# A change to a kernel

A Trainium2 kernel in raw Bass. Each change is traced through the code before it is run; then its result is given, and at the end why.

## The inputs

From the reference program:

~~~python
D_MODEL = 1024
BATCH = 1
SEQ = 512
DEPTH = 2
N_MIXERS = 2
N_HGRN_LAYERS = (DEPTH + 1) // 2
N_ATTN_LAYERS = DEPTH // 2
HGRN_EXPAND = 128
HGRN_HEADS = D_MODEL // HGRN_EXPAND
HGRN_KEY_DIM = HGRN_EXPAND
HGRN_VAL_DIM = D_MODEL // HGRN_HEADS
HGRN_QK_WIDTH = HGRN_HEADS * HGRN_KEY_DIM
HGRN_V_WIDTH = HGRN_HEADS * HGRN_VAL_DIM
HGRN_IN_WIDTH = 2 * HGRN_QK_WIDTH + 2 * HGRN_V_WIDTH
HGRN_CHUNK = 64
ATTN_HEAD_DIM = 128
DILATED_GROUPS = ((128, 1), (512, 4), (2048, 16))
HEADS_PER_GROUP = 4
N_GROUPS = len(DILATED_GROUPS)
ATTN_HEADS = HEADS_PER_GROUP * N_GROUPS
ATTN_WIDTH = ATTN_HEADS * ATTN_HEAD_DIM
ROPE_THETA = 10000.0
D_FF = ((8 * D_MODEL // 3 + 255) // 256) * 256
NORM_EPS = 1e-6
DEPTH_2 = 1
D_RNN = D_MODEL
RG_HEADS = 4
RG_BLOCK = D_RNN // RG_HEADS
RG_C = 8.0
CONV4_WIDTH = 4
D_CONV = D_MODEL
CONV3_WIDTH = 3
D_FF_2 = ((8 * D_MODEL + 3 * 256 - 1) // (3 * 256)) * 256
PLE_DIM = 256
EPS = 1e-6
W_IN = sum(IN_SPLITS)
_drawn_inputs = setup_inputs
def setup_inputs(seed=0):
    out = dict(first_inputs(seed))
    for name, value in second_inputs(seed + 1).items():
        if name != "x":
            out[name + "_2"] = value
    return out
def setup_inputs(seed=0):
    import zlib
    import numpy as np
    out = dict(_drawn_inputs(seed))
    spreads = {}
    factors = {'hgrn_out_norm': 3.08,
     'b_rg_r_2': 61.482,
     'b_rg_i_2': 32.893,
     'g_ple_2': 7.301,
     'norm_ffn': 3.586,
     'attn_w_qkv': 3.229,
     'attn_w_out': 3.226}
    for name, (base, spread) in spreads.items():
        noise = np.random.default_rng([zlib.crc32(name.encode()), seed]).standard_normal(out[name].shape)
        drawn = base * np.exp(spread * noise) if base else spread * noise
        out[name] = __import__('jax').numpy.asarray(drawn.astype(out[name].dtype))
    for name, factor in factors.items():
        out[name] = (out[name] * factor).astype(out[name].dtype)
    return out
~~~

## The kernel

This version passes the check below. Parts that the changes do not touch are left out, as marked.

~~~python
from contextlib import ExitStack
import itertools
import numpy as np
import concourse.bass as bass
from concourse import mybir
F32 = mybir.dt.float32
F32R = mybir.dt.float32r
U8 = mybir.dt.uint8
ALU = mybir.AluOpType
# ... lines 10 to 15 stand in the diff
DFF = 2816
FT = DFF // P
TT = S // P
HG = 8
AH = 12
GH = 4
# ... lines 22 to 25 left out
CUT = 32
LEVELS = (64, 32, 16, 8, 4, 2, 1)
EPS = 1e-6
ATT_SCALE = 128 ** -0.5
MASKED = -1e30
RG_C = 8.0
V_NORM = 0
# ... lines 33 to 64 left out
SQ0 = [KC * m for m in range(5)] + [KC * (m + 1) for m in range(5, 8)]
GAIN = [V_NORM + KC * m for m in range(5)] + [V_NORM + KC * (m + 1) for m in range(5, 8)]
TWIN = 4
HALVED = 4
WARM = 10
def splits_before(m):
    return m - 1 + (m > TWIN)
PAN = panel_plan()
GRP = group_plan()
# ... lines 74 to 96 left out
        self.eng, self.sem, self.base, self.k, self.i, self.per = eng, sem, 0, 0, None, 0
    def now(self):
        return self.base + self.k if self.i is None else self.per * self.i + (self.base + self.k)
    def step(self, ins):
        ins.then_inc(self.sem, 1)
        self.k += 1
    def settle(self):
        self.eng.wait_ge(self.sem, self.now())
    def link(self, ins):
        self.step(ins)
        self.settle()
# ... lines 108 to 112 left out
        self.base += self.per * n
        self.k, self.i = 0, None
# ... lines 115 to 120 stand in the diff
        def sb(name, shape, dt=F32):
            return ctx.enter_context(nc.sbuf_tensor(name, shape, dt))
        def sem(name):
            return ctx.enter_context(nc.semaphore(name))
        h = sb("h", [P, KC, S])
        raw = sb("raw", [P, 2, PANEL])
        w_hi = sb("w_hi", [P, 2, PANEL], F32R)
        w_lo = sb("w_lo", [P, 2, PANEL], F32R)
        sq = sb("sq", [P, 2, S])
        region = {"un": (nc.sbuf_base + 31) // 32 * 32, "sq": (nc.sbuf_base + 31) // 32 * 32 - 2 * UNIT}
        un = sb("un", [P, 2, S])
        ssq = sb("ssq", [P, S])
        region["ssq2"] = (nc.sbuf_base + 31) // 32 * 32
        ssq2 = sb("ssq2", [P, S])
        rstd2 = sb("rstd2", [P, S])
        rstd = sb("rstd", [P, S])
        rcol = sb("rcol", [P, 2 * TT])
        ones_r = sb("ones_r", [P, P], F32R)
        ones = ones_r[:].bitcast(F32)
        ident = sb("ident", [P, P])
        vecs = sb("vecs", [P, V_ALL])
        eps = sb("eps", [P, 1])
        lb = sb("lb", [P, 6, KC])
        spl = sb("spl", [P, 6, KC])
        lmask = sb("lmask", [P, len(LEVELS) + 1, P], U8)
# ... lines 146 to 156 stand in the diff
        sb("region_a", [P, 2 * FT * S])
        def place(name, where, unit, shape, dt=F32):
            return nc.alloc_sbuf_tensor_at(name, shape, dt, offset=region[where] + int(unit * UNIT))
        u_hi = place("u_hi", "u", 0, [P, KC, S], F32R)
        u_lo = place("u_lo", "u", KC, [P, KC, S], F32R)
# ... lines 162 to 171 left out
        gate = place("gate", "a", 36, [P, 4, S])
# ... lines 173 to 193 left out
        erow = place("erow", "a", 12, [GH, 3, S])
        fac = place("fac", "a", 36, [P, 3, S], F32R)
        trow = place("trow", "a", 39, [GH, S])
# ... lines 197 to 209 left out
        sum_hi = [place(f"sum_hi{a}", where, 0, [P, S], F32R) for a, where in enumerate(("sq", "un"))]
        sum_lo = [place(f"sum_lo{a}", where, 1, [P, S], F32R) for a, where in enumerate(("sq", "un"))]
# ... lines 212 to 215 left out
        PB = [ctx.enter_context(nc.psum_tensor(f"bank{i}", [P, S], F32)) for i in range(8)]
# ... lines 217 to 235 left out
        dve_chain = sem("dve_chain")
        masks_ready = sem("masks_ready")
# ... lines 238 to 243 stand in the diff
        columns_done = sem("columns_done")
        columns_scaled = sem("columns_scaled")
        rstd_ready = sem("rstd_ready")
# ... lines 247 to 257 left out
        u_ready = sem("u_ready")
# ... lines 259 to 298 left out
        max_ready = sem("max_ready")
# ... lines 300 to 309 left out
        sums_ready = sem("sums_ready")
        lrows_done = sem("lrows_done")
# ... lines 312 to 317 stand in the diff
        sel_ready = sem("sel_ready")
        fac_ready = sem("fac_ready")
# ... lines 320 to 345 left out
        kept_upper = sem("kept_upper")
        kept_lower = sem("kept_lower")
# ... lines 348 to 353 stand in the diff
        def vec(first, j):
            return vecs[:, first + j:first + j + 1]
# ... lines 356 to 421 left out
        def weigh_bank(hd):
            return PB[7] if hd < GH else PB[(4, 5, 6, 7, 2, 3, 2, 3)[hd - GH]]
        def factor_bank(hd):
            return PB[(5, 6, 7, 4)[hd % 4]]
        def scores_of(hd):
            return s_ab[0 if hd < GH else hd % 2]
# ... lines 428 to 435 stand in the diff
            return t.rearrange("p (a r) -> p a r", r=TT)
        def lrow(g):
            return ssq[0:GH, :] if g == 2 else sq[0:GH, g, :]
# ... lines 439 to 455 left out
        def tokens(t):
            return slice(t * S // 2, (t + 1) * S // 2)
# ... lines 458 to 463 left out
        def parts_before(t, j):
            return HALVED * t + j
# ... lines 466 to 471 left out
        def _(sp):
# ... lines 473 to 489 left out
            sp.dma_start(h[:, 1, :], x_v[:, 1, :]).then_inc(x_loaded[0], 16)
            first_weights(1)
            for j in range(1, KC // 2):
                sp.dma_start(h[:, 2 * j:2 * j + 2, :], x_v[:, 2 * j:2 * j + 2, :]).then_inc(x_loaded[j], 16)
                first_weights(j + 1)
            for n in range(2, 4):
                sp.dma_start(raw[:, n % 2, :], wall[MIX[n]]).then_inc(raw_loaded[n % 2], 16)
            sp.dma_start(ident[:], ident_d).then_inc(const_loaded, 16)
            sp.dma_start(amask[:], amask_d).then_inc(const_loaded, 16)
            sp.dma_start(lmask_f[:], lmask_d).then_inc(const_loaded, 16)
            sp.wait_ge(consts_ready, 2)
            for a in (0, FAC_LO):
                sp.dma_start(sel[a:a + GH, :, :], sel_d).then_inc(const_loaded, 16)
            for n in range(4, HOUT):
                sp.wait_ge(lo_ready, n - 1)
                sp.dma_start(raw[:, n % 2, :], wall[MIX[n]]).then_inc(raw_loaded[n % 2], 16)
            load_panels(HOUT, PAN["a0"] + 2)
            sp.wait_ge(panel_done, PAN["a0"])
            sp.dma_start(cs[:], cs_d).then_inc(cs_loaded, 16)
            load_panels(PAN["a0"] + 2, PAN["attn_out"] + 2)
            sp.wait_ge(pv_done, GH)
            sp.wait_ge(qk_ready, 12)
            for n in range(TT):
                sp.wait_ge(v2_taken, n + 1)
                for b in range(TT if n < TT - 1 else 2):
                    sp.dma_start(av_moved[n][CUT * b:CUT * (b + 1), :], av[b::TT, 2, n, :])                        .then_inc(v_moved if n < TT - 1 else last_v_moved, 16)
            load_panels(PAN["attn_out"] + 2, PAN["down2"] + 4)
            sp.wait_ge(act_ready, 3 * FT)
            sp.dma_start(un[:], p_t.rearrange("(k p) s -> p k s", p=P)).then_inc(p_loaded, 16)
            load_panels(PAN["down2"] + 4, PAN["ple"])
            for p in range(PAN["ple"], PAN["end"]):
                at = PAN["end"] - 1 if p == PAN["ple"] else p - 1
                sp.wait_ge(lo_ready, p - 1)
# ... lines 523 to 529 stand in the diff
        def _(pool):
            def lo(p, s, i=None):
                q = p if i is None else i * 2 + p
# ... lines 533 to 600 left out
            for p in range(PAIRS):
# ... lines 602 to 635 left out
                else:
                    for l in range(1, STEPS):
# ... lines 638 to 642 left out
                        elif l == 6:
# ... lines 644 to 646 left out
            lo_panels(HOUT + 2, PAN["ple"] + 1)
            pool.wait_ge(lo_ready, PAN["ple"] + 1)
# ... lines 649 to 654 stand in the diff
            def af(out, in_, func, **k):
                return nc.scalar.activation(out, in_, func, **k)
            def conv(p, i=None, step=2):
                s = p % 2
                if i is None:
# ... lines 660 to 665 left out
                af(w_hi[:, s, :], raw[:, s, :], ACT.Copy).then_inc(hi_ready, 1)
            def squares(m, j):
                if m == 7:
                    af(sq8[:, j, :], h[:, j, :], ACT.Square).then_inc(sq_ready, 1)
                    return
                for a in range(2 if m == TWIN else 1):
                    n = SQ0[m] + (2 * j + a if m == TWIN else j)
                    if n >= 2:
                        act.wait_ge(sum_added, n - 1)
                    k = {"scale": vec(GAIN[m], j)} if a else {}
                    af(sq[:, n % 2, :], h[:, j, :], ACT.Square, **k).then_inc(sq_ready, 1)
            def gain_of(m, j):
                return vec(GAIN[m] + (KC if m == TWIN else 0), j)
            def upper(m, j):
# ... lines 680 to 682 left out
                else:
                    act.wait_ge(h_ready, KC * (m - 1 if m <= TWIN else m) + j + 1)
# ... lines 685 to 694 stand in the diff
                    ch.link(af(rstd2[:], MS[:], ACT.Ln, bias=eps[:, 0:1], scale=1.0 / DM))
                    af(rstd2[:], rstd2[:], ACT.Exp, scale=-0.5).then_inc(r4_ready, 1)
                    act.wait_ge(t5_ready, 1)
                    ch.link(af(rstd[:], sq[:, 0, :], ACT.Ln, bias=eps[:, 0:1], scale=1.0 / DM))
                    af(rstd[:], rstd[:], ACT.Exp, scale=-0.5).then_inc(r5_ready, 1)
# ... lines 700 to 704 left out
                af(rstd[:], rstd[:], ACT.Exp, scale=-0.5).then_inc(rstd_ready, 1)
                if m == 0:
                    ch.link(af(rcol[:, 0:TT], rcol[:, 0:TT], ACT.Exp, scale=-0.5))
            def column_scale():
                act.wait_ge(columns_done, 1)
                bank = PB[5][:, 0:2 * TT * CUT].rearrange("p (k c) -> p k c", c=CUT)
                af(rcol[:], bank[:, :, 0], ACT.Copy).then_inc(columns_scaled, 1)
                act.wait_ge(columns_scaled, 1)
            def residual(p0, per, m, ahead=False):
                for q in range(4):
# ... lines 715 to 720 left out
                    if not (ahead and q < 2):
                        conv(p0 + per * (q + 1) + 1)
# ... lines 723 to 728 stand in the diff
                    conv(PAN[f"up{f}"] + s + 2)
                    if s == 0:
                        norm_scale(m)
                    act.wait_ge(sgin_ready, FT * f + s + 1)
                    af(sq[:, s, :], sq[:, s, :], ACT.Silu).then_inc(sg_ready, 1)
                with act.Fori(0, FT // 2 - 1) as i:
                    for s in range(2):
                        conv(PAN[f"up{f}"] + s + 4, i)
                        act.wait_ge(sgin_ready, i * 2 + (FT * f + s + 3))
                        af(sq[:, s, :], sq[:, s, :], ACT.Silu).then_inc(sg_ready, 1)
# ... lines 739 to 742 left out
            def first_squares(j):
                af(first_sq[:, j, :], h[:, j, :], ACT.Square).then_inc(sq_ready, 1)
# ... lines 745 to 862 left out
            def exps(hd):
                act.wait_ge(max_ready, hd + 1)
                r = 4 * (hd % 2)
# ... lines 866 to 872 stand in the diff
                ins.then_inc(p_ready, 1)
            def turned(hd):
                act.wait_ge(pt_done, hd + 1)
                if hd < GH:
                    af(pt_b[:, 1:TT, :], MS[:, P:S].rearrange("p (n c) -> p n c", c=P), ACT.Copy)
                af(turned_scores(hd), turn_bank(hd)[:].rearrange("p (n c) -> p n c", c=P), ACT.Copy)\
                    .then_inc(pt_ready, 1)
            def halves(g, t):
                for c in range(2):
                    bank = qk_banks(g, t)[c]
                    act.wait_ge(qk_ready, 4 * g + t)
                    af(rot[0:64, c, :], bank[64:128, :], ACT.Copy)
                    af(rot[64:128, c, :], bank[0:64, :], ACT.Copy).then_inc(rot_ready, 1)
            def values(g, c):
# ... lines 887 to 894 left out
                if g == 2:
                    ins.then_inc(v2_taken, 1)
                    if c % 2:
                        act.wait_ge(v2_taken, c + 1)
                        act.sem_inc(group_free, 1)
                        if c == TT - 1:
                            for b in range(2, TT):
                                act.dma_start(av_moved[c][CUT * b:CUT * (b + 1), :], av[b::TT, 2, c, :])                                    .then_inc(last_v_moved, 16)
# ... lines 903 to 907 left out
            def attended(hd):
                act.wait_ge(pv_done, hd + 1)
                af(in_order(o_raw[:, hd, :], hd // GH), by_residue(weigh_bank(hd)[:], hd // GH), ACT.Copy)\
                    .then_inc(oraw_ready, 1)
            def weighted_upper(hd):
                act.wait_ge(prod_ready, hd + 1)
                af(ao_hi[:, hd, :], factor_bank(hd)[:], ACT.Copy).then_inc(aohi_ready, 1)
            for t in range(4):
# ... lines 916 to 921 stand in the diff
                    conv(PAN["a0"] + t + 2)
                if t == 3:
# ... lines 924 to 948 left out
            exps(10)
# ... lines 950 to 962 stand in the diff
                weighted_upper(hd)
# ... lines 964 to 980 left out
            for t in range(4):
                for c in range(2):
                    j = 2 * t + c
                    act.wait_ge(rx_scaled, j + 1)
                    af(x4[:, j, :], rx_banks(t)[c][:], ACT.Identity, scale=vec(V_C4W + 3 * KC, j),
                       bias=vec(V_C4B, j)).then_inc(rx_tapped, 1)
                if t < 3:
                    conv(PAN["rx"] + t + 3)
                for j in (2 * t, 2 * t + 1):
                    act.wait_ge(x4_made, j + 1)
                    af(x4_hi[:, j, :], x4[:, j, :], ACT.Copy).then_inc(x4_upper, 1)
# ... lines 992 to 1021 left out
            for j in range(KC):
# ... lines 1023 to 1026 left out
                af(asq[:, s, :], rr[:, j, :], ACT.Exp, scale=spl[:, 5, j:j + 1]).then_inc(decay_ready, 1)
                af(rr[:, j, :], rr[:, j, :], ACT.Exp, scale=spl[:, 4, j:j + 1]).then_inc(decay_ready, 1)
                conv(PAN["bg"] + j + 2)
                act.wait_ge(bin_ready, j + 1)
                af(un[:, s, :], un[:, s, :], ACT.Tanh, scale=0.5).then_inc(sgc_ready, 1)
# ... lines 1032 to 1036 left out
            for j in range(KC):
# ... lines 1038 to 1041 left out
                af(sq[:, s, :], sq[:, s, :], ACT.Gelu_apprx_tanh).then_inc(gel_ready, 1)
                af(un[:, s, :], un[:, s, :], ACT.Tanh, scale=0.5).then_inc(gel_ready, 1)
# ... lines 1044 to 1046 left out
                af(m_hi[:, j, :], un[:, s, :], ACT.Copy, scale=0.5).then_inc(mhi_ready, 1)
            residual(PAN["rg_out"], 1, 5)
            ffn(2, 5)
            for q in range(4):
# ... lines 1051 to 1054 left out
                for c in range(2):
                    cut = tokens(0) if (q, c) == (3, 1) else slice(0, S)
                    ins = af(side[:, 2 * q + c, cut], ple_banks(q)[c][:, cut], ACT.Copy)
                    if q == 0 and c == 0:
# ... lines 1059 to 1066 stand in the diff
            conv(PAN["gate"] + 1)
            norm_scale(6)
            nc.scalar.preload_act_table_set("exp_and_others")
            for q in range(HALVED // 2):
                conv(PAN["gate"] + q + 2)
                for c in range(2):
# ... lines 1073 to 1075 left out
                    af(b, b, ACT.Tanh, scale=0.5).then_inc(sgate_ready, 1)
# ... lines 1077 to 1079 left out
            def part_gate(t, j):
                act.wait_ge(pin_ready, parts_before(t, j) + 1)
                b = part_bank(t, j)[:, tokens(t)]
                af(late_gate if (t, j) == (1, 7) else b, b, ACT.Tanh, scale=0.5).then_inc(sgate_ready, 1)
            def part_square(t, j):
                act.wait_ge(h_ready, KC * 7 + parts_before(t, j) + 1)
                af(sq8[:, j, tokens(t)], h[:, j, tokens(t)], ACT.Square).then_inc(sq_ready, 1)
# ... lines 1087 to 1089 left out
            def last_factor(t):
                af(sum_bank(t)[:, tokens(t)], rstd[:, tokens(t)], ACT.Exp, scale=-0.5).then_inc(rstd_ready, 1)
# ... lines 1092 to 1101 left out
            nc.scalar.preload_act_table_set("exp_and_others")
# ... lines 1103 to 1105 left out
            part_square(1, 6)
            part_gate(1, 7)
# ... lines 1108 to 1113 stand in the diff
                    .then_inc(out_stored, 16)
        @block.vector
        def _(dve):
            ch = Chain(dve, dve_chain)
            tt, ts, stt = nc.vector.tensor_tensor, nc.vector.tensor_scalar, nc.vector.scalar_tensor_tensor
            cp = nc.vector.tensor_copy
            def lower(m, j):
                dve.wait_ge(uhi_ready, KC * m + j + 1)
                stt(u_lo[:, j, :], h[:, j, :], vec(GAIN[m] + (KC if m == TWIN else 0), j), u_hi[:, j, :].bitcast(F32),
                    ALU.mult, ALU.subtract).then_inc(u_ready, 1)
            def sums(m, j):
                for a in range(2 if m == TWIN else 1):
                    n = SQ0[m] + (2 * j + a if m == TWIN else j)
                    total = ssq2 if a else ssq
                    dve.wait_ge(sq_ready, n + 1)
                    if j == 0:
                        ins = cp(total[:], sq[:, n % 2, :])
                    else:
                        dve.wait_ge(sum_added, n)
                        ins = tt(total[:], total[:], sq[:, n % 2, :], ALU.add)
                    ins.then_inc(sum_added, 1)
            def residual(p0, g0, per, r, m):
                for q in range(4):
                    dve.wait_ge(panel_done, p0 + per * (q + 1))
                    for c in range(2):
                        j = 2 * q + c
                        tt(h[:, j, :], h[:, j, :], pair(g0 + q)[c][:], ALU.add).then_inc(h_ready, 1)
                    dve.wait_ge(h_ready, KC * r + 2 * q + 2)
                    dve.sem_inc(group_free, 1)
                    for c in range(2):
                        lower(m, 2 * q + c)
# ... lines 1145 to 1155 stand in the diff
                dve.wait_ge(ready, before + 2)
                dve.sem_inc(group_free, 1)
            def ffn(f, r, m):
                dve.wait_ge(rstd_ready, m + 1)
                with dve.Fori(0, FT // 2) as i:
                    ch.enter(i, 4)
                    for s in range(2):
                        g = GRP[f"up{f}"] + s
                        dve.wait_ge(panel_done, i * 2 + (PAN[f"up{f}"] + s + 1))
                        tt(sq[:, s, :], pair(g)[0][:], rstd[:], ALU.mult).then_inc(sgin_ready, 1)
                        tt(un[:, s, :], pair(g)[1][:], rstd[:], ALU.mult).then_inc(group_free, 1)
# ... lines 1167 to 1170 left out
                        tt(act_lo[:, i * 2 + s, :], un[:, s, :], act_hi[:, i * 2 + s, :].bitcast(F32),
                           ALU.subtract).then_inc(act_ready, 1)
                ch.leave(FT // 2)
                if f == 2:
                    dve.wait_ge(p_loaded, 16)
                    ch.link(cp(p_hi[:], un[:]))
                    tt(p_lo[:], un[:], p_hi[:].bitcast(F32), ALU.subtract).then_inc(pf_ready, 1)
                residual(PAN[f"down{f}"], GRP[f"down{f}"], 3, r, m + 1)
            dve.wait_ge(vecs_loaded, 16)
            def first_sums(j):
                total = PB[6][:]
                dve.wait_ge(sq_ready, j + 1)
                if j == 1:
                    tt(total, first_sq[:, 0, :], first_sq[:, 1, :], ALU.add).then_inc(sum_added, 2)
                elif j:
                    dve.wait_ge(sum_added, j)
                    tt(total if j < KC - 1 else ssq[:], total, first_sq[:, j, :], ALU.add).then_inc(sum_added, 1)
# ... lines 1188 to 1270 left out
            def take_products(p):
                dve.wait_ge(lev_done, 2 * STEPS * p + 2)
                for b in range(P // CUT):
                    at = slice(CUT * b, CUT * (b + 1))
                    bank = PB[5][at, 0:2 * TT * CUT].rearrange("p (n c) -> p n c", c=CUT)
# ... lines 1276 to 1279 left out
            def take_level(p, l):
# ... lines 1281 to 1292 left out
                bank = level_bank(l)[:].rearrange("p (a n c) -> p a n c", a=2 * TT, c=span_of(l))
                nc.vector.copy_predicated(later_half(scores_of_pair[p % 2][:], l), level_mask(l), bank)\
                    .then_inc(lev_free, 2)
            def chunk_states(hd):
                bank, to = tail_bank(hd), states_of(hd)
# ... lines 1298 to 1451 left out
            def rotate(g, t):
                for c in range(2):
                    j = (t // 2) * AH + GH * g + 2 * (t % 2) + c
                    dve.wait_ge(rot_ready, 2 * (4 * g + t) + c + 1)
                    bank = qk_banks(g, t)[c][:]
# ... lines 1457 to 1467 left out
            def maxima(hd):
                r = 4 * (hd % 2)
                s_h = scores_of(hd)[:]
                dve.wait_ge(s_done, hd + 1)
                bank = score_bank(hd)[:].rearrange("p (n c) -> p n c", c=P)
                if hd >= 2 * GH:
                    ch.settle()
                    s_h = blocks_of(hd).rearrange("p (n c) -> p n c", c=CUT)
                    bank = score_bank(hd)[:, 0:TT * CUT].rearrange("p (n c) -> p n c", c=CUT)
                    mask = amask[:, 2:3, 0:CUT].to_broadcast([P, TT, CUT])
                else:
                    mask = spread(0)
                ch.step(tt(s_h, bank, mask, ALU.add))
                if hd < GH:
# ... lines 1482 to 1498 stand in the diff
                if g == 0:
                    cp(o_raw[:, hd, :], weigh_bank(hd)[:]).then_inc(oraw_ready, 1)
                else:
                    cp(in_order(o_raw[:, hd, :], g), by_residue(weigh_bank(hd)[:], g)).then_inc(oraw_ready, 1)
# ... lines 1503 to 1512 left out
            dve.wait_ge(rstd_ready, 3)
# ... lines 1514 to 1560 left out
            dve.wait_ge(lrows_done, 1)
            for g in range(3):
# ... lines 1563 to 1578 stand in the diff
                bank = factor_bank(hd)[:]
                tt(bank, o_raw[:, hd, :], bank, ALU.mult).then_inc(prod_ready, 1)
# ... lines 1581 to 1592 left out
            tt(sq[:, 0, :], sq[:, 0, :], PB[5][:], ALU.mult).then_inc(t5_ready, 1)
            dve.wait_ge(r5_ready, 1)
            ch.link(tt(rstd[:], rstd[:], rstd2[:], ALU.mult))
            dve.sem_inc(rstd_ready, 1)
            def rx_scale(t):
                dve.wait_ge(panel_done, PAN["rx"] + t + 1)
                for c in range(2):
                    b = rx_banks(t)[c][:]
                    tt(b, b, rstd[:], ALU.mult).then_inc(rx_scaled, 1)
# ... lines 1602 to 1718 left out
            def late_gated():
# ... lines 1720 to 1723 left out
                stt(h[:, 7, tokens(1)], x, 0.5, h[:, 7, tokens(1)], ALU.mult, ALU.add).then_inc(h_ready, 1)
            def last_square():
                dve.wait_ge(h_ready, KC * 7 + parts_before(1, 7) + 1)
                x = h[:, 7, tokens(1)]
                tt(sq8[:, 7, tokens(1)], x, x, ALU.mult).then_inc(sq_ready, 1)
            def part_out(t, a, b):
                dve.wait_ge(rstd_ready, 8 + t)
                dve.wait_ge(sq_ready, SQ0[7] + parts_before(t, 7) + 1)
                for j in range(a, b):
                    x = h[:, j, tokens(t)]
                    stt(x, x, vec(GAIN[7], j), sum_bank(t)[:, tokens(t)], ALU.mult, ALU.mult).then_inc(out_ready, 1)
# ... lines 1735 to 1750 left out
            part_out(0, 4, 5)
            part_scaled(1, 7)
# ... lines 1753 to 1760 stand in the diff
                return nc.tensor.matmul(out, lhsT, rhs, start=start, stop=stop, skip_group_check=True)
            def at(c, i, step):
                return c if i is None else i * step + c
            def panel(p, g, x_hi, x_lo, i=None, pstep=2, gstep=2, ks=tuple(range(KC)), first=True, last=True,
                      inputs=None, m=None, banks=None, norm_at=None, late=False, beside=None, free=None):
                s, nk = p % 2, len(ks)
                banks = banks or pair(g)
                w = [t[:, s, :].rearrange("p (k c) -> p k c", c=HALF) for t in (w_hi, w_lo)]
                pe.wait_ge(hi_ready, at(p + 1, i, pstep))
                if first and free:
                    pe.wait_ge(*free)
                elif first:
                    pe.wait_ge(group_free, at(g + 1, i, gstep))
# ... lines 1774 to 1780 stand in the diff
                    if inputs is not None:
                        pe.wait_ge(inputs[0], inputs[1] + k + 1)
                    for c in range(2):
                        mm(banks[c][:], w[0][:, n, c * P:(c + 1) * P], x_hi[:, k, :], first and n == 0, False)
                        mm(banks[c][:], w[0][:, n, c * P:(c + 1) * P], x_lo[:, k, :], False, False)
                if norm_at is not None:
                    norm(m)
                if beside is not None:
                    beside(nk)
                pe.wait_ge(lo_ready, at(p + 1, i, pstep))
                for c in range(2):
                    for n, k in enumerate(ks):
                        ins = mm(banks[c][:], w[1][:, n, c * P:(c + 1) * P], x_hi[:, k, :], False,
                                 last and n == nk - 1)
                if late:
                    pe.wait_ge(inputs[0], inputs[1] + last_k + 1)
                    for c in range(2):
                        for a, (v, x) in enumerate(((w[0], x_hi), (w[0], x_lo), (w[1], x_hi))):
                            ins = mm(banks[c][:], v[:, nk - 1, c * P:(c + 1) * P], x[:, last_k, :], False, a == 2)
                ins.then_inc(panel_done, 1)
# ... lines 1801 to 1841 left out
            def by_tokens(p0, g, n_th, tile_of, beside=None):
                for s in range(2):
# ... lines 1844 to 1847 left out
                    for t in range(TT):
# ... lines 1849 to 1859 left out
                        elif s:
                            ins.then_inc(tok_done, 1)
                        if beside:
                            beside(s, t)
            def norm(m):
# ... lines 1865 to 1872 stand in the diff
                if m == 0:
                    for t in range(TT):
                        ins = mm(PB[5][:, t:t + 1], near(ssq, t), ones[:, 0:1])
                ins.then_inc(ms_ready, 1)
            def token_columns():
                pe.wait_ge(rstd_ready, 3)
# ... lines 1879 to 1883 left out
            def last_sum(t):
                left = (6, 7) if t else ()
                pe.wait_ge(sum_added, SQ0[7] + (10 if t else 8))
                ins = mm(sum_bank(t)[:, tokens(t)], ones[:], ssq[:, tokens(t)], True, not left)
                for j in left:
                    pe.wait_ge(sq_ready, SQ0[7] + parts_before(t, j) + 1)
# ... lines 1890 to 1931 left out
            def near(t, n):
                return t[:, n * P:(n + 1) * P]
# ... lines 1934 to 2024 left out
            def outputs(hd):
# ... lines 2026 to 2028 left out
                bank = tail_bank(hd)
# ... lines 2030 to 2117 left out
            def weigh(hd):
                g, c = hd // GH, (hd % GH) * P
                bank = weigh_bank(hd)
# ... lines 2121 to 2126 left out
                for n in range(TT):
                    if (hd, n) == (2 * GH, TT - 1):
                        pe.wait_ge(last_v_moved, 16 * TT)
                    ins = mm(near(bank, n), (av_moved[n] if g == 2 else av[:, g, n, :])[:, c:c + P], turned_scores(hd)[:, n, :], True, g > 0 or n == 0)
                    if g == 0 and n:
# ... lines 2132 to 2141 stand in the diff
                if hd < 4:
                    pe.wait_ge(oraw_ready, 2 * GH)
                else:
                    pe.wait_ge(ao_ready, hd - 3)
                mm(factor_bank(hd)[:], sel_r[:, hd % GH, :], fac[:, hd // GH, :]).then_inc(fac_done, 1)
            panel(PAN["a0"], GRP["a0"], u_hi, u_lo, inputs=(u_ready, KC * 2))
# ... lines 2148 to 2166 left out
            def beside_v1(s, t):
# ... lines 2168 to 2174 left out
                elif (s, t) == (1, 3):
                    pe.wait_ge(max_ready, AH)
                    pe.wait_ge(pt_ready, 2 * GH)
                    rows(mst, mrows_done)
            def beside_v2(s, t):
                if (s, t) == (0, 1):
                    pe.wait_ge(row_diff, 1)
                    pe.wait_ge(sums_ready, 1)
                    rows(lst, lrows_done)
                elif (s, t) == (0, 3):
# ... lines 2185 to 2190 stand in the diff
                    factor(0)
                    factor(1)
                elif (s, t) == (1, 2):
                    factor(2)
                    factor(3)
                elif (s, t) == (1, 3):
# ... lines 2197 to 2222 left out
            for t in range(4):
                if t == 3:
                    pe.wait_ge(t5_ready, 1)
                panel(PAN["rx"] + t, GRP["rx"] + min(t, 1), u_hi, u_lo, banks=rx_banks(t), m=TWIN if t == 1 else None,
                      inputs=None if t else (u_ready, KC * TWIN))
# ... lines 2228 to 2251 left out
            for q in range(4):
                if q != 2:
                    pe.wait_ge(group_free, GRP["ple"] + q + 1)
                for c in range(2):
                    j = 2 * q + c
                    cut = tokens(0) if j == KC - 1 else slice(0, S)
                    for k in range(2):
                        for a, (v, x) in enumerate(((w[0], p_hi), (w[0], p_lo), (w[1], p_hi))):
# ... lines 2260 to 2267 stand in the diff
                mm(part_bank(0, 6)[:, 0:P], ones[:], ones[:])
            last_sum(1)
def _tiles(v):
    return np.asarray(v).reshape(-1, P).T
def _panel(w, ks, cols):
    t = np.asarray(w).reshape(-1, P, w.shape[-1])[list(ks)][:, :, cols]
    t = t.transpose(1, 0, 2).reshape(P, -1)
    return np.pad(t, ((0, 0), (0, PANEL - t.shape[1])))
def _panels(i):
    def cols(*starts):
# ... lines 2278 to 2327 left out
    return np.eye(P, dtype=np.float32), cs.astype(np.float32), lmask, amask.astype(np.float32), sel
def kernel(**inputs):
# ... lines 2330 to 2332 left out
    ident, cs, lmask, amask, sel = _constants()
# ... lines 2334 to 2345 left out
~~~

## The check

Each version is built for the chip and then run in the instruction-level simulator with its race detector on. The run must end, and the outputs must be finite and agree with the reference within bounds. A version can fail by a data race, a semaphore race, a deadlock, NaN or inf, wrong values, a read of memory that it has not written, or a refusal by the build. The simulator fills memory that was never written with NaN and refuses most reads of bytes that still belong to an earlier tile.

## Change 1, to the kernel above

~~~diff
--- before.py
+++ after.py
@@ -10,6 +10,7 @@
 ACT = mybir.ActivationFunctionType
 AX_X = mybir.AxisListType.X
 P = 128
+HP = P // 2
 S = 512
 DM = 1024
 KC = DM // P
@@ -115,6 +116,9 @@
 FIRST_CUTS = (0, 1, 2, 4, 6, KC)
 FIRST_PIECES = list(zip(FIRST_CUTS, FIRST_CUTS[1:]))
 FAC_LO = 32
+ROWS = 2 * CUT + GH
+def row_of(hd):
+    return CUT * (hd // GH) + hd % GH
 def build(nc, wall, x_t, p_t, vecs_d, ident_d, cs_d, lmask_d, amask_d, sel_d, out_t):
     with ExitStack() as ctx:
         UNIT = 4 * S
@@ -146,11 +150,10 @@
         amask = sb("amask", [P, 4, P])
         region["sel"] = (nc.sbuf_base + 31) // 32 * 32
         sel = sb("sel", [P, GH, P])
-        mst = sb("mst", [P, AH, TT])
-        lst = sb("lst", [P, AH, TT])
         cols = sb("cols", [P, 8, TT])
         k_endt, state = (t[:, 0:3 * P].rearrange("p (c d) -> p c d", d=P) for t in (ssq, ssq2))
-        sb("pad", [P, 16])
+        mst, lst = (t[:, 0:ROWS * TT].rearrange("p (g n) -> p g n", n=TT) for t in (ssq2, rstd2))
+        sb("pad", [P, 16 + 2 * AH * TT])
         region["u"] = (nc.sbuf_base + 31) // 32 * 32
         sb("region_u", [P, 2 * KC * S])
         region["a"] = (nc.sbuf_base + 31) // 32 * 32
@@ -238,6 +241,8 @@
         h_ready = sem("h_ready")
         sq_ready = sem("sq_ready")
         sum_added = sem("sum_added")
+        sum_turned = sem("sum_turned")
+        sum_folded = sem("sum_folded")
         sum_upper = sem("sum_upper")
         sum_split = sem("sum_split")
         ms_ready = sem("ms_ready")
@@ -312,6 +317,8 @@
         lrow_ready = sem("lrow_ready")
         row_diff = sem("row_diff")
         row_exp = sem("row_exp")
+        sums_joined = sem("sums_joined")
+        join_inverse = sem("join_inverse")
         fac_made = sem("fac_made")
         fac_zeroed = sem("fac_zeroed")
         fac_upper = sem("fac_upper")
@@ -348,6 +355,11 @@
         last_part = sem("last_part")
         late_side = sem("late_side")
         out_ready = sem("out_ready")
+        out_ready_pool = sem("out_ready_pool")
+        rstd_out = sem("rstd_out")
+        gained = sem("gained")
+        def turn_of(m, a):
+            return (un if m == TWIN and a == 0 else sq)[0:HP, 1, :]
         def wait_apart(eng, s, value):
             eng.wait_ge(s, value)
             eng.sem_inc(waits_apart, 1)
@@ -428,8 +440,10 @@
         def turned_scores(hd):
             return pt_a[:] if hd < GH else aqk[:, AH + hd, :].rearrange("p (n c) -> p n c", c=P)
         def row_bank(g):
-            t = PB[5 + g][0:GH, :]
+            t = PB[5][CUT * g:CUT * g + GH, :]
             return by_residue(t, g) if g else in_order(t)
+        def inverse_row():
+            return PB[7][0:GH, :]
         def in_order(t, g=1):
             if g == 2:
                 return t.rearrange("p (a b r) -> p a b r", b=TT, r=TT)
@@ -523,7 +537,10 @@
                 sp.dma_start(raw[:, p % 2, :], wall[at]).then_inc(raw_loaded[p % 2], 16)
             out_v = out_t.rearrange("(k p) s -> p k s", p=P)
             for t, a, b in ((0, 0, 2), (0, 2, 4), (0, 4, 6), (0, 6, 8), (1, 0, 1), (1, 2, 4), (1, 6, 8)):
-                sp.wait_ge(out_ready, KC * t + b)
+                if (t, a) == (1, 6):
+                    sp.wait_ge(out_ready_pool, 2)
+                else:
+                    sp.wait_ge(out_ready, KC * t + b)
                 sp.dma_start(out_v[:, a:b, tokens(t)], h[:, a:b, tokens(t)]).then_inc(out_stored, 16)
             sp.wait_ge(out_stored, 16 * 9)
         @block.gpsimd
@@ -649,6 +666,11 @@
             nc.gpsimd.tensor_copy(kept_lo[:], side_weights(w_lo)[:, :, 7 * P:8 * P]).then_inc(kept_lower, 1)
             pool.wait_ge(kept_lower, 1)
             lo_panels(PAN["ple"] + 1, PAN["end"])
+            pool.wait_ge(rstd_out, 1)
+            pool.wait_ge(gained, 2)
+            for j in (6, 7):
+                x = h[:, j, tokens(1)]
+                nc.gpsimd.tensor_tensor(x, x, rstd[:, tokens(1)], ALU.mult).then_inc(out_ready_pool, 1)
         @block.scalar
         def _(act):
             ch = Chain(act, act_chain)
@@ -685,10 +707,14 @@
                 if m == TWIN and j == 0:
                     act.wait_ge(gains_joined, 1)
                 af(u_hi[:, j, :], h[:, j, :], ACT.Copy, scale=gain_of(m, j)).then_inc(uhi_ready, 1)
+            def turned_sums(m):
+                for a in range(2 if m == TWIN else 1):
+                    act.wait_ge(sum_added, SQ0[m] + (2 * KC - 1 + a if m == TWIN else KC))
+                    af(turn_of(m, a), (ssq2 if a else ssq)[HP:P, :], ACT.Copy).then_inc(sum_turned, 1)
             def upper_sums(m):
                 for a in range(2 if m == TWIN else 1):
-                    act.wait_ge(sum_added, SQ0[m] + (2 * KC - 1 + a if m == TWIN else KC))
-                    af(sum_hi[a][:], (ssq2 if a else ssq)[:], ACT.Copy).then_inc(sum_upper, 1)
+                    act.wait_ge(sum_folded, splits_before(m) + a + 1)
+                    af(sum_hi[a][0:HP, :], (ssq2 if a else ssq)[0:HP, :], ACT.Copy).then_inc(sum_upper, 1)
             def norm_scale(m):
                 act.wait_ge(ms_ready, m + 1)
                 if m == TWIN:
@@ -723,6 +749,7 @@
                     for j in (2 * q, 2 * q + 1):
                         squares(m, j)
                 if m < 6:
+                    turned_sums(m)
                     upper_sums(m)
             def ffn(f, m):
                 for s in range(2):
@@ -866,7 +893,7 @@
                 for n in range(TT):
                     s_n = scores_of(hd)[:, n, :] if hd < 2 * GH else blocks_of(hd)[:, n * CUT:(n + 1) * CUT]
                     ins = af(s_n, s_n, ACT.Exp, bias=cols[:, r + 1, n:n + 1], scale=ATT_SCALE,
-                             accum_out=lst[:, hd, n:n + 1])
+                             accum_out=lst[:, row_of(hd), n:n + 1])
                     if hd < GH and n:
                         ins = af(s_ab[1][:, n, :], s_ab[1][:, n, :], ACT.Exp, bias=cols[:, r + 1, n:n + 1],
                                  scale=ATT_SCALE, accum_out=cols[:, r + 3, n:n + 1])
@@ -916,6 +943,7 @@
                 act.wait_ge(panel_done, PAN["a0"] + t + 1)
                 if t == 0:
                     conv(PAN["a0"] + t + 2)
+                    nc.scalar.preload_act_table_set("natural_log_exp_and_others")
                     norm_scale(2)
                 halves(0, t)
                 if t:
@@ -950,13 +978,16 @@
             exps(11)
             act.wait_ge(row_diff, 1)
             af(erow[:], erow[:], ACT.Exp, scale=ATT_SCALE).then_inc(row_exp, 1)
+            act.wait_ge(sums_joined, 1)
+            ch.link(af(trow[:], trow[:], ACT.Ln))
+            af(inverse_row(), trow[:], ACT.Exp, scale=-1.0).then_inc(join_inverse, 1)
             conv(PAN["v2"] + 2)
-            for hd in range(4, 6):
-                attended(hd)
             act.wait_ge(fac_zeroed, 1)
             for g in range(3):
                 act.wait_ge(fac_made, g + 1)
                 af(fac[0:GH, g, :], erow[:, g, :], ACT.Copy).then_inc(fac_upper, 1)
+            for hd in range(4, 6):
+                attended(hd)
             values(2, 0)
             values(2, 1)
             for hd in (0, 1):
@@ -1059,8 +1090,9 @@
                         act.wait_ge(group_free, GRP["ple"] + 2)
                 ins.then_inc(group_free, 1)
                 if q == 1:
+                    turned_sums(6)
+                elif q == 2:
                     upper_sums(6)
-                elif q == 2:
                     act.wait_ge(hi_ready, PAN["ple"] + 1)
                     af(kept_hi[:], side_weights(w_hi)[:, :, 7 * P:8 * P], ACT.Copy).then_inc(kept_upper, 1)
                     act.wait_ge(kept_upper, 1)
@@ -1108,6 +1140,8 @@
             nc.scalar.preload_act_table_set("natural_log_exp_and_others")
             last_log(1)
             last_factor(1)
+            act.wait_ge(rstd_ready, 9)
+            af(rstd[:, tokens(1)], rstd[:, tokens(1)], ACT.Exp, scale=-0.5).then_inc(rstd_out, 1)
             for a, b in ((1, 2), (4, 6)):
                 act.wait_ge(out_ready, KC + b)
                 act.dma_start(out_t.rearrange("(k p) s -> p k s", p=P)[:, a:b, tokens(1)], h[:, a:b, tokens(1)])\
@@ -1145,11 +1179,13 @@
                     for c in range(2):
                         sums(m, 2 * q + c)
                 for a in range(2 if m == TWIN else 1):
+                    total = (ssq2 if a else ssq)[0:HP, :]
+                    dve.wait_ge(sum_turned, splits_before(m) + a + 1)
+                    tt(total, total, turn_of(m, a), ALU.add).then_inc(sum_folded, 1)
+                for a in range(2 if m == TWIN else 1):
                     dve.wait_ge(sum_upper, splits_before(m) + a + 1)
-                    if m == TWIN:
-                        dve.wait_ge(sum_added, SQ0[m] + 2 * KC)
-                    tt(sum_lo[a][:], (ssq2 if a else ssq)[:], sum_hi[a][:].bitcast(F32), ALU.subtract)\
-                        .then_inc(sum_split, 1)
+                    tt(sum_hi[a][HP:P, :], (ssq2 if a else ssq)[0:HP, :], sum_hi[a][0:HP, :].bitcast(F32),
+                       ALU.subtract).then_inc(sum_split, 1)
             def scaled_pair(g, tiles, ready, before):
                 for c in range(2):
                     tt(tiles[c], pair(g)[c][:], rstd[:], ALU.mult).then_inc(ready, 1)
@@ -1482,17 +1518,17 @@
                     prev = PB[6][:, P:S].rearrange("p (n c) -> p n c", c=P)
                     ch.step(tt(s_ab[1][:, 1:TT, :], prev, spread(1, TT - 1), ALU.add))
                 ch.settle()
-                ch.step(nc.vector.tensor_reduce(mst[:, hd, :], s_h, AX_X, ALU.max))
+                ch.step(nc.vector.tensor_reduce(mst[:, row_of(hd), :], s_h, AX_X, ALU.max))
                 if hd < GH:
                     ch.link(nc.vector.tensor_reduce(cols[:, r + 3, 1:TT], s_ab[1][:, 1:TT, :], AX_X, ALU.max))
-                    ch.step(tt(mst[:, hd, 1:TT], mst[:, hd, 1:TT], cols[:, r + 3, 1:TT], ALU.max))
+                    ch.step(tt(mst[:, row_of(hd), 1:TT], mst[:, row_of(hd), 1:TT], cols[:, r + 3, 1:TT], ALU.max))
                 ch.settle()
-                ts(cols[:, r + 1, :], mst[:, hd, :], -ATT_SCALE, None, ALU.mult).then_inc(max_ready, 1)
+                ts(cols[:, r + 1, :], mst[:, row_of(hd), :], -ATT_SCALE, None, ALU.mult).then_inc(max_ready, 1)
             def head_sums(hd):
                 r = 4 * (hd % 2)
                 dve.wait_ge(p_ready, hd + 1)
                 if hd < GH:
-                    ch.step(tt(lst[:, hd, 1:TT], lst[:, hd, 1:TT], cols[:, r + 3, 1:TT], ALU.add))
+                    ch.step(tt(lst[:, row_of(hd), 1:TT], lst[:, row_of(hd), 1:TT], cols[:, r + 3, 1:TT], ALU.add))
             def attended(hd):
                 dve.wait_ge(pv_done, hd + 1)
                 g = hd // GH
@@ -1563,16 +1599,16 @@
                 tt(in_order(lrow(g), g), row_bank(g), in_order(erow[:, g, :], g), ALU.mult).then_inc(lrow_ready, 1)
             dve.wait_ge(lrow_ready, 3)
             ch.link(tt(trow[:], lrow(0), lrow(1), ALU.add))
-            ch.link(tt(trow[:], trow[:], lrow(2), ALU.add))
-            ch.link(nc.vector.reciprocal(trow[:], trow[:]))
+            tt(trow[:], trow[:], lrow(2), ALU.add).then_inc(sums_joined, 1)
+            dve.wait_ge(join_inverse, 1)
             for g in range(3):
-                tt(erow[:, g, :], erow[:, g, :], trow[:], ALU.mult).then_inc(fac_made, 1)
-            for hd in (6, 7):
-                attended(hd)
+                tt(erow[:, g, :], erow[:, g, :], inverse_row(), ALU.mult).then_inc(fac_made, 1)
             for g in range(3):
                 dve.wait_ge(fac_upper, g + 1)
                 tt(fac[FAC_LO:FAC_LO + GH, g, :], erow[:, g, :], fac[0:GH, g, :].bitcast(F32), ALU.subtract)\
                     .then_inc(fac_ready, 1)
+            for hd in (6, 7):
+                attended(hd)
             def weighted(hd):
                 dve.wait_ge(fac_done, hd + 1)
                 dve.wait_ge(oraw_ready, hd + 1)
@@ -1753,8 +1789,12 @@
             part_out(0, 5, 6)
             late_gated()
             last_square()
+            dve.wait_ge(sq_ready, SQ0[7] + parts_before(1, 7) + 1)
+            for j in (6, 7):
+                x = h[:, j, tokens(1)]
+                ts(x, x, vec(GAIN[7], j), None, ALU.mult).then_inc(gained, 1)
             part_out(0, 6, 8)
-            part_out(1, 0, 8)
+            part_out(1, 0, 6)
         @block.tensor
         def _(pe):
             def mm(out, lhsT, rhs, start=True, stop=True):
@@ -1774,7 +1814,7 @@
                 if late:
                     ks, last_k, last = ks[:-1], ks[-1], False
                 for n, k in enumerate(ks):
-                    if m is not None and n == nk // 2 and norm_at is None:
+                    if m is not None and n == nk // 2 + (m == TWIN) and norm_at is None:
                         norm(m)
                     if beside is not None:
                         beside(n)
@@ -1865,8 +1905,7 @@
                 if 0 < m < 7:
                     for a, bank in enumerate((MS, PB[5]) if m == TWIN else (MS,)):
                         pe.wait_ge(sum_split, splits_before(m) + a + 1)
-                        mm(bank[:], ones_r[:], sum_hi[a][:], True, False)
-                        ins = mm(bank[:], ones_r[:], sum_lo[a][:], False, True)
+                        ins = mm(bank[:], ones_r[:], sum_hi[a][:])
                 else:
                     pe.wait_ge(sum_added, SQ0[m] + KC)
                     ins = mm(MS[:], ones[:], ssq[:])
@@ -2132,10 +2171,8 @@
                         ins = mm(near(bank, n), av[:, g, n - 1, c:c + P], pt_b[:, n, :], False, True)
                 ins.then_inc(pv_done, 1)
             def rows(src, done):
-                for g in range(3):
-                    for n in range(TT):
-                        ins = nc.tensor.transpose(PB[5 + g][0:GH, n * P:(n + 1) * P],
-                                                  src[:, GH * g:GH * (g + 1), n], ident[:])
+                for n in range(TT):
+                    ins = nc.tensor.transpose(near(PB[5][0:ROWS, :], n), src[:, :, n], ident[:])
                 ins.then_inc(done, 1)
             def factor(hd):
                 pe.wait_ge(fac_ready, hd // GH + 1)
@@ -2185,6 +2222,8 @@
                     pe.wait_ge(lrow_ready, 3)
                 elif (s, t) == (1, 0):
                     for hd in (4, 5, 6, 7):
+                        if hd == 7:
+                            pe.wait_ge(fac_made, 3)
                         weigh(hd)
                 elif (s, t) == (1, 1):
                     pe.wait_ge(sel_ready, 1)
@@ -2260,8 +2299,7 @@
                             ins = mm(ple_banks(q)[c][:, cut], v[:, k, j * P:(j + 1) * P], x[:, k, cut],
                                      k == 0 and a == 0, k == 1 and a == 2)
                 ins.then_inc(side_done if q < 3 else panel_done, 1)
-            norm(6)
-            panel(PAN["gate"], GRP["gate"], u_hi, u_lo, inputs=(u_ready, KC * 6))
+            panel(PAN["gate"], GRP["gate"], u_hi, u_lo, inputs=(u_ready, KC * 6), m=6)
             panel(PAN["gate"] + 1, GRP["gate"] + 1, u_hi, u_lo)
             last_gates()
             for _ in range(6):
~~~

### Trace

1. Hunks in order:
- `HP` = 64; `ROWS` = 68; `row_of` gives 0-3, 32-35, 64-67.
- `mst`, `lst` become views of 272 columns of `ssq2` and `rstd2`; `pad` grows by 96.
- New semaphores: `sum_turned`, `sum_folded`, `sums_joined`, `join_inverse`, `out_ready_pool`, `rstd_out`, `gained`. `turn_of` uses slot 1 of `sq` or `un`.
- `row_bank` moves into PB[5] at partition 32g; `inverse_row` is PB[7][0:4].
- SP's store (1,6) waits on `out_ready_pool`; Pool multiplies h tiles 6 and 7.
- ACT: `turned_sums`, changed `upper_sums`, row indices, a table preload, Ln/Exp inverse, `attended` 4-5 moved, ple order, a final Exp into `rstd`.
- DVE: folding, split, maxima rows, join without reciprocal, `attended` 6-7 moved, `gained`, `part_out(1, 0, 6)`.
- PE: norm position, one matmul per norm sum, four transposes in `rows`, wait before weigh(7), norm 6 inside the gate panel.

2. Space. `mst` and `lst` each took 48 floats; `pad` goes from 16 to 112. The sum is unchanged, so `region["u"]` and what lies after it keep their offsets.

3. Folding, ordinary m=1. `SQ0[1]` = 8, and ACT waits `sum_added` 16, so all squares are consumed and both `sq` slots are free. It copies ssq[64:128] to sq[0:64, 1]. DVE waits `sum_turned` 1, since `splits_before(1)` = 0, and adds into ssq[0:64]. ACT waits `sum_folded` 1 and writes sum_hi[0][0:64], which is sq slot 0. DVE waits `sum_upper` 1 and writes the remainder to sum_hi[0][64:128]. Ones over 128 partitions then sum high and low parts of 64 folded rows: the same total. Both SBUF inputs of each DVE op start at partition 0, and only the outputs move; legal.

4. Folding at m=4. `SQ0[4]` = 32. For a=0 the wait is 32+15 = 47: ssq's last term is n=46, so ssq is complete. Square n=47 may still be read from sq slot 1; is it overwritten? `turn_of` gives un slot 1 there, so no. For a=1 the wait is 48, and sq slot 1 is then free. sum_hi[1] is un slot 0, disjoint from un slot 1. Counts: splits_before(4) = 3 gives values 4 and 5; m=5 gives 6; m=6 gives 7. No two norms share a value.

5. Could m=6 deadlock? DVE's residual waits `sum_turned` 7, posted by ACT after ple q=1, and `sum_upper` 7 after q=2. ACT's q=2 copy needs PE's q=2 matmuls, which skip the `group_free` wait. Their p_hi and p_lo were posted by `pf_ready` before that residual, and `lower(6, ...)` precedes the fold. ACT increments `group_free` before the sums. No cycle is visible. norm(6) now runs at gate n=4, while `conv(PAN["gate"] + 1)` concerns the other weight slot; `ms_ready` still reaches 7.

6. Norm position for TWIN is n == 5 of 8, so it is still reached once. MS and PB[5] were already written beside that open panel.

7. Rows: `src[:, :, n]` is [128, 68], output PB[5][0:68, 128n:128n+128]. n=0 covers columns 0-127 and n=3 covers 384-511, all one bank. Group g lands at partitions 32g to 32g+3, matching `row_bank`. The lst pass waits `row_diff` 1 before overwriting the mst rows, and weigh(5) into PB[5] follows `pe.wait_ge(lrow_ready, 3)`. In the lrow product the bank is the only PSUM input.

8. Rows 4-31 and 36-63 of the views receive no max or sum. Do they poison anything? An output row i depends only on column i of the source, so stale or NaN junk stays in PSUM partitions that `row_bank` never reads. But were those bytes written before? For ssq2, `state` covers columns 0-383, beyond 272, if the HGRN part writes it all. For rstd2, the printed writers are norm_scale at TWIN, later than attention. `region["ssq2"]` exists for a tile placed over ssq2, perhaps spanning rstd2 too, but that placement is left out. This remains open.

9. Lifetimes: `mst` is read by PE after `max_ready` 12 and `lst` after `sums_ready`. The next printed writes of ssq2 (sums, m=4, a=1) and rstd2 (Ln at TWIN) follow attn_out, which follows the factors. Whether a tile placed in that region is live during attention is not shown.

10. Join. DVE posts `sums_joined` on the second add, ACT does Ln linked to Exp, and writes PB[7][0:4] in fp32, which the PSUM page allows. The sums are positive, so Ln is finite. DVE multiplies erow by PB[7], with one PSUM input. Could PE overwrite PB[7] meanwhile? Heads 4-6 go to PB[4], PB[5], PB[6]; hd 7 waits `fac_made` 3, after all three reads. Earlier PB[7] users preceded the old row transposes into that bank; their reads on DVE and ACT come before this point in the printed order.

11. Cycle check there. PE posts `lrows_done` at v2 (0,1), and DVE needs only that and `row_exp`. ACT posts `row_exp`, then waits `sums_joined`: satisfied without PE's second half. `conv(PAN["v2"] + 2)` needs the first half of v2, whose matmuls come before the wait for `lrow_ready` 3. ACT's fac uppers need `fac_made`; DVE's lowers need `fac_upper`; then ACT takes attended 4-5 and DVE 6-7. PE factor(0) waits `oraw_ready` 8 after weigh 4-7 were issued. It terminates.

12. Tail. ACT waits `rstd_ready` 9, its own last factor, then exponentiates `rstd[:, tokens(1)]` in place, the log that last_factor(1) used. DVE waits `sq_ready` 64+12 = 76, so all squares of h tiles 6 and 7 are taken, then applies the gain. Pool waits `gained` 2 and `rstd_out` 1 and multiplies: gain times rstd, as part_out does. Operands are all SBUF, legal on Pool.

13. Store counts: out_ready reaches 8+6 = 14. The waits are 9 and 12 on SP, 10 and 14 on ACT; tiles 6-7 wait `out_ready_pool` 2. Stores are 7+2 = 9, matching 16*9. part_out(1, ...) skips 6 and 7, so none is scaled twice.

14. ACT functions: Copy, Ln and Exp fit the preloaded set; the early preload alters timing only.

15. Weighing: the semaphore counts, bank reuse and arithmetic close. The riskiest access is the transpose of `src[:, :, n]` over unwritten rows of rstd2: its values are closed by row_bank's `PB[5][CUT * g:CUT * g + GH, :]`, but its earlier writer lies in lines left out. The forecast is a pass, with an unwritten read as the main alternative.

Verdict before the run: it passes the check (chance of passing: 66 in 100).

### Result

The version passed the check.

## Why change 1 passed

A near version was refused by the build:

~~~text
ValueError: I-664: Engine Pool is invalid for TensorScalarPtr instruction. Must be DVE. A scalar_tensor_tensor runs only on the Vector engine (DVE), and the compiler refuses the program. Use nc.vector.scalar_tensor_tensor
  line 2377, in kernel: build(nc, *args, out)
  line 545, in build: @block.gpsimd
  line 672, in _: nc.gpsimd.scalar_tensor_tensor(x, x, vec(GAIN[7], j), rstd[:, tokens(1)], ALU.mult, ALU.mult)\
~~~

From that version to this one:

~~~diff
--- before.py
+++ after.py
@@ -358,4 +358,5 @@
         out_ready_pool = sem("out_ready_pool")
         rstd_out = sem("rstd_out")
+        gained = sem("gained")
         def turn_of(m, a):
             return (un if m == TWIN and a == 0 else sq)[0:HP, 1, :]
@@ -667,9 +668,8 @@
             lo_panels(PAN["ple"] + 1, PAN["end"])
             pool.wait_ge(rstd_out, 1)
-            pool.wait_ge(sq_ready, SQ0[7] + parts_before(1, 7) + 1)
+            pool.wait_ge(gained, 2)
             for j in (6, 7):
                 x = h[:, j, tokens(1)]
-                nc.gpsimd.scalar_tensor_tensor(x, x, vec(GAIN[7], j), rstd[:, tokens(1)], ALU.mult, ALU.mult)\
-                    .then_inc(out_ready_pool, 1)
+                nc.gpsimd.tensor_tensor(x, x, rstd[:, tokens(1)], ALU.mult).then_inc(out_ready_pool, 1)
         @block.scalar
         def _(act):
@@ -1790,4 +1790,8 @@
             late_gated()
             last_square()
+            dve.wait_ge(sq_ready, SQ0[7] + parts_before(1, 7) + 1)
+            for j in (6, 7):
+                x = h[:, j, tokens(1)]
+                ts(x, x, vec(GAIN[7], j), None, ALU.mult).then_inc(gained, 1)
             part_out(0, 6, 8)
             part_out(1, 0, 6)
~~~

The easiest place to break was the handover of `h` tiles 6 and 7 to Pool. The message states the rule: `scalar_tensor_tensor` runs only on the Vector engine. The near version issued `nc.gpsimd.scalar_tensor_tensor(x, x, vec(GAIN[7], j), rstd[:, tokens(1)], ALU.mult, ALU.mult)` and was refused. This version splits the product. Vector applies the gain with `ts(x, x, vec(GAIN[7], j), None, ALU.mult).then_inc(gained, 1)`, and Pool runs `nc.gpsimd.tensor_tensor(x, x, rstd[:, tokens(1)], ALU.mult)`, an instruction that the Trainium skill's GPSIMD page lists for that engine. All operands are in SBUF.

The split adds a writer before Pool, and three waits order it. `dve.wait_ge(sq_ready, SQ0[7] + parts_before(1, 7) + 1)` is 64 + 11 + 1 = 76, so the last squares have read the tiles before the gain overwrites them. `pool.wait_ge(gained, 2)` covers both gains. `rstd_out` covers the Exp that turns `rstd` from a logarithm into the factor. SP stores the pair only at `out_ready_pool` 2.

The near run shows only the engine refusal. What removing one of the new waits would do was not run.

On a chip. No chip run of this version is shown, and a pass in the simulator leaves that open.

The trace in hindsight. The forecast was right. Step 12 decided it: 64 + 12 = 76, `gained` 2 and `rstd_out` 1 recount correctly. Its "legal on Pool" rested on the operands being in SBUF and did not separate the two-input form from the three-operand one that the builder refuses. Steps 8 and 9 rested on left-out lines for who first writes `rstd2` and what overlaps `ssq2`; step 10 partly guessed at earlier users of PB[7]. No unwritten read or race was reported there.

To carry over. When work moves from Vector to Pool, check that the exact instruction form is allowed on Pool, since `scalar_tensor_tensor` is not. If the operation is split between the engines, check that a semaphore orders each half after the readers and writers of the same bytes.
